# A change to a kernel

A Trainium2 kernel in raw Bass. Each change is traced through the code before it is run; then its result is given, and at the end why.

## The inputs

From the reference program:

~~~python
D_MODEL = 1024
BATCH = 1
SEQ = 512
DEPTH = 2
DEC_BATCH = 8
DEC_SEQ = 1
PAST_LEN = 4096
PAGE_SIZE = 128
D_MIX = 2 * D_MODEL
CONV_WIDTH = 4
CHUNK = 64
NORM_EPS = 1e-6
SSD_WIDTH = D_MIX // 2
SSD_HEAD_DIM = 64
SSD_HEADS = SSD_WIDTH // SSD_HEAD_DIM
SSD_GROUPS = 2
SSD_HPG = SSD_HEADS // SSD_GROUPS
SSD_STATE = 128
SSD_CONV_DIM = SSD_WIDTH + 2 * SSD_GROUPS * SSD_STATE
RET_WIDTH = D_MIX // 4
RET_HEADS = 4
RET_HEAD_DIM = RET_WIDTH // RET_HEADS
ROPE_BASE = 10000.0
LRU_WIDTH = D_MIX // 4
LRU_BLOCKS = 8
LRU_BLOCK_DIM = LRU_WIDTH // LRU_BLOCKS
LRU_C = 8.0
IN_WIDTH = SSD_WIDTH + SSD_CONV_DIM + SSD_HEADS + 4 * RET_WIDTH + 2 * LRU_WIDTH
PEER_KEYS = 128
PEER_EXPERTS = PEER_KEYS * PEER_KEYS
PEER_HEADS = 8
PEER_TOPK = 16
PEER_QUERY_DIM = 256
PEER_HALF = PEER_QUERY_DIM // 2
PEER_TOKEN_BLOCK = 256
kernel_name = 'hymba_ssd_retnet_rglru_peer_step'
~~~

The reference program's inputs, by name, type and shape:

~~~text
x_prompt: float32 [1, 512, 1024]
x_sample: float32 [8, 1, 1024]
state_ssd: float32 [2, 8, 16, 128, 64]
state_ssd_conv: float32 [2, 8, 3, 1536]
state_ret: float32 [2, 8, 4, 128, 128]
state_lru: float32 [2, 8, 512]
state_lru_conv: float32 [2, 8, 3, 512]
norm1_w: float32 [2, 1024]
w_in: float32 [2, 1024, 5648]
ssd_conv_w: float32 [2, 4, 1536]
ssd_conv_b: float32 [2, 1536]
ssd_dt_bias: float32 [2, 16]
ssd_a_log: float32 [2, 16]
ssd_d: float32 [2, 16]
ssd_norm_w: float32 [2, 1024]
lru_conv_w: float32 [2, 4, 512]
lru_conv_b: float32 [2, 512]
lru_wa: float32 [2, 8, 64, 64]
lru_ba: float32 [2, 512]
lru_wi: float32 [2, 8, 64, 64]
lru_bi: float32 [2, 512]
lru_lambda: float32 [2, 512]
w_out: float32 [2, 2048, 1024]
norm2_w: float32 [2, 1024]
peer_wq: float32 [2, 1024, 2048]
peer_keys: float32 [2, 8, 2, 128, 128]
peer_u: float32 [2, 16384, 1024]
peer_v: float32 [2, 16384, 1024]
final_norm_w: float32 [1024]
~~~

## The kernel

This version passes the check below. Parts that the changes do not touch are left out, as marked.

~~~python
from contextlib import ExitStack
import numpy as np
import concourse.bass as bass
from concourse import mybir
F32 = mybir.dt.float32
U32 = mybir.dt.uint32
ACT = mybir.ActivationFunctionType
ALU = mybir.AluOpType
AX = mybir.AxisListType
DEPTH, D, SEQ, NS = 2, 1024, 512, 8
T = SEQ + NS
HALF = T // 2
PAST = 4096
EPS = 1e-6
KT = D // 128
H_SSD, P_SSD, N_SSD = 16, 64, 128
H_RET, D_RET = 4, 128
KEYS, H_PEER, TOPK = 128, 8, 16
HC = 2 * H_PEER
SLOTS = H_PEER * TOPK
CH = 128
NCH = SEQ // CH
XBC, XR, KV, Q, Z, G, GATE = 0, 12, 16, 24, 28, 36, 40
NT = 44
Y_SSD, Y_RET, MIX = 16, 24, 28
UNITS = NT + 16 + 16
# ... lines 27 to 39 stand in the diff
CHEAD = 16
# ... lines 41 to 47 stand in the diff
            return ctx.enter_context(nc.sbuf_tensor(name, shape, F32))
        def sem(name):
            return ctx.enter_context(nc.semaphore(name))
        xT = sb("xT", [128, KT, T])
        hT = sb("hT", [128, KT, T])
        ring = sb("ring", [128, RING, 8, 128])
        C = sb("C", [128, NCST])
        mask = ctx.enter_context(nc.sbuf_tensor("mask", [128, 2, 128], mybir.dt.bfloat16))
# ... lines 56 to 67 left out
        PN = NT * T
        AN = PN + 11360
        AR = sb("AR", [128, AN])
        P = AR[:, 0:PN].rearrange("p (i t) -> p i t", t=T)
        top = [PN]
        def take(shape):
            n = int(np.prod(shape))
            ap = AR[:, top[0]:top[0] + n]
            top[0] += n
            assert top[0] <= AN, (top[0], AN)
            if len(shape) == 2:
                ap = ap.rearrange("p (a b) -> p a b", b=shape[1])
            if len(shape) == 3:
                ap = ap.rearrange("p (a b c) -> p a b c", b=shape[1], c=shape[2])
            return ap
# ... lines 83 to 95 left out
        S = take((H_SSD, P_SSD))
        Sr = take((H_RET, D_RET))
        top[0] = PN
# ... lines 99 to 103 left out
        top[0] = PN
# ... lines 105 to 112 left out
        R_CUM, R_NCUM, R_DT, R_TE = range(4)
        def row(i):
            return (rows_kept[0:H_SSD, i, :] if i < 4 else rows_tmp[0:H_SSD, i - 4, :])
# ... lines 116 to 128 stand in the diff
        i_f = take((HC, TOPK))
        c_top = take((H_PEER, TOPK))
        sel = take((H_PEER, TOPK)).bitcast(U32)
# ... lines 132 to 149 stand in the diff
        def halves(bank):
            return PS[:, bank:bank + 2, 0:HALF]
        def two(ap):
            return ap.rearrange("p (h t) -> p h t", h=2)
        def hs(i):
            return slice(i * HALF, (i + 1) * HALF)
        ld_x, ld_small, ld_keys = sem("ld_x"), sem("ld_small"), sem("ld_keys")
        ld_w = [sem(f"ld_w{i}") for i in range(RING)]
        w_free, pj, pj_free = sem("w_free"), sem("pj"), sem("pj_free")
# ... lines 159 to 161 left out
        conv, act_x, mixin = sem("conv"), sem("act_x"), sem("mixin")
        rot_p, rot_x = sem("rot_p"), sem("rot_x")
# ... lines 164 to 168 left out
        ck_seg, ck_exp, ck_m = sem("ck_seg"), sem("ck_exp"), sem("ck_m")
        ck_y, ck_yr, ck_ye = sem("ck_y"), sem("ck_yr"), sem("ck_ye")
        ck_st, ck_S, st_p = sem("ck_st"), sem("ck_S"), sem("st_p")
        s_t, s_tk = sem("s_t"), sem("s_tk")
        s_rm, s_bc, s_new = sem("s_rm"), sem("s_bc"), sem("s_new")
        s_y, s_ye = sem("s_y"), sem("s_ye")
        ld_s, st_s = ([sem(f"{n}_s{i}") for i in range(RING)] for n in ("ld", "st"))
        yn_y, yn_sq, yn_ss, yn_rt, yn_m = (sem(f"yn_{n}") for n in ("y", "sq", "ss", "rt", "m"))
        yn_g = sem("yn_g")
        lr_p, lr_a, lr_t = sem("lr_p"), sem("lr_a"), sem("lr_t")
# ... lines 179 to 193 stand in the diff
        def apart(eng):
            eng.sem_inc(passed, 1)
        class Order:
            def __init__(self, eng, s):
                self.eng, self.s, self.n, self.settled = eng, s, 0, 0
            def restart(self):
                assert self.settled == self.n
                apart(self.eng)
                self.eng.sem_clear(self.s)
                self.n = self.settled = 0
            def mark(self, ins):
                ins.then_inc(self.s, 1)
                self.n += 1
            def settle(self):
                self.eng.wait_ge(self.s, self.n)
                self.settled = self.n
# ... lines 210 to 231 stand in the diff
                        load_unit(g, s)
                for g in range(G_OUT + 1):
                    for s in range(RING):
                        if g == 0:
                            sp.wait_ge(w_free, freed + NT + s + 1)
                        elif g % 2:
                            sp.wait_ge(w_half, l * KT + (g // 2) * RING + s + 1)
                        else:
                            sp.wait_ge(pj, tiles + (g // 2 - 1) * RING + s + 1)
                        load_unit(G_IN + g, s)
                with sp.Fori(1, 4) as g:
# ... lines 243 to 292 stand in the diff
                pool.wait_ge(act_x, 16 * l + 16 + 1)
                pool.wait_ge(rot_x, 8 * l + 8 + 1)
                pool.wait_ge(dt_r, l + 1)
                apart(pool)
                with pool.Fori(0, NS // RING) as i:
                    for b in range(RING):
                        pool.wait_ge(st_s[b], 32 * (l * (NS // RING) + i) + 1)
# ... lines 300 to 322 left out
                pool.wait_ge(x_mid, KT * l + KT)
                apart(pool)
# ... lines 325 to 335 stand in the diff
        def _(pe):
            mm = pe.matmul
            def sums(src, bank, done, base):
                for k in range(KT):
                    pe.wait_ge(done, base + k + 1)
                    for h in range(2):
                        last = mm(PS[:, bank + h, 0:HALF], ones, src[:, k, hs(h)], start=(k == 0), stop=(k == KT - 1))
                return last
            def unit(l, g, s, b, k0, k1, src, first=True, final=True, normed=None):
                pe.wait_ge(ld_w[s], (l * (UNITS // RING) + g) * 16 + 16)
                for h in range(2):
                    for k in range(8):
                        if normed is not None and h == 0:
                            pe.wait_ge(n_h, normed + k + 1)
                        last = mm(PS[:, 2 * b + h, 0:HALF], ring[:, s, k, :], src[:, k0 + k, hs(h)],
# ... lines 351 to 357 stand in the diff
                pe.wait_ge(pj_free, tile0 + 1)
                for h in range(2):
                    for k in range(KT):
                        if h == 0:
                            pe.wait_ge(n_h, 2 * l * KT + k + 1)
                        last = mm(PS[0:H_SSD, 6 + h, 0:HALF], wd[:, k, :], hT[:, k, hs(h)], start=(k == 0), stop=(k == KT - 1))
# ... lines 364 to 506 left out
                with pe.Fori(0, 2) as g:
# ... lines 508 to 513 left out
                    for s in range(RING):
                        unit(l, NT // RING + 2 * g + 1, s, s, MIX + 8, None, P, first=False).then_inc(pj, 1)
                pe.wait_ge(pj_free, tile0 + NT + 1 + 5 + 2)
                sums(hT, 0, n_sq, (2 * l + 1) * KT).then_inc(n_ss, 1)
                with pe.Fori(0, 4) as g:
# ... lines 519 to 616 stand in the diff
                    act.wait_ge(pj, tile0 + g * RING + s + 2)
                    own.then(A(two(P[:, g * RING + s, :]), halves(2 * (s % 2)), func))
                    act.sem_inc(pj_free, 1)
                    act.sem_inc(w_free, 1)
                    act.sem_inc(done, 1)
# ... lines 622 to 705 left out
                A(two(rs), halves(4), ACT.Sqrt, bias=eps[:, 0:1], scale=1.0 / D).then_inc(yn_rt, 1)
                act.wait_ge(lr_a, 8 * l + 8)
                for i in range(4):
                    A(la[:, i, :], hT[:, i, :], ACT.Exp, scale=c8[:, 4, i:i + 1]).then_inc(lr_t, 1)
                    A(lt[:, i, :], hT[:, i, :], ACT.Tanh, scale=c8[:, 5, i:i + 1]).then_inc(lr_t, 1)
                act.wait_ge(lr_t, 9 * l + 8)
# ... lines 712 to 718 stand in the diff
                with act.Fori(0, 4) as g:
                    own.restart()
                    for s in range(RING):
                        act.wait_ge(pj, tile0 + NT + 9 + g * RING + s + 1)
                        own.then(A(two(qT[:, g * RING + s, :]), halves(2 * (s % 2)), ACT.Copy))
# ... lines 724 to 796 stand in the diff
        def _(dve):
            own = Order(dve, v_seq)
            ts, tt, stt = dve.tensor_scalar, dve.tensor_tensor, dve.scalar_tensor_tensor
            def norm(m, w_col):
                dve.wait_ge(n_rt, m + 1)
                own.then(dve.reciprocal(rs, rs))
                for k in range(KT):
                    stt(hT[:, k, :], xT[:, k, :], w_col[:, k:k + 1], rs, ALU.mult, ALU.mult).then_inc(n_h, 1)
            def log1p_of(e, s, w, acc):
# ... lines 806 to 812 left out
                own.then(stt(acc, acc, 1.0, s, ALU.add, ALU.mult))
            dve.memset(eps[:, :], EPS).then_inc(dt_q, 1)
# ... lines 815 to 821 stand in the diff
                norm(2 * l, col[:, C_N1:C_N1 + 8])
                dve.wait_ge(small_out, l + 1)
# ... lines 824 to 991 left out
                with dve.Fori(0, 2) as g:
                    own.restart()
                    for m in range(RING):
                        dve.wait_ge(pj, tile0 + NT + 1 + g * RING + m + 1)
                        X = two(xT[:, g * RING + m, :])
                        own.then(tt(X, X, halves(2 * m), ALU.add))
                        dve.sem_inc(x_mid, 1)
# ... lines 999 to 1092 stand in the diff
    import concourse.bacc as _bacc
    from concourse.bass_utils import run_bass_kernel_spmd as _run
    i = {k: np.ascontiguousarray(v) for k, v in inputs.items()}
# ... lines 1096 to 1098 left out
    ins = {"x": stream.reshape(T, KT, 128).transpose(2, 1, 0)}
    wi = i["w_in"]
    cut = lambda a, b: wi[:, :, a:b]
# ... lines 1102 to 1104 left out
    units = lambda a: a.reshape(DEPTH, -1, 8, 128, a.shape[2] // 128, 128).transpose(0, 4, 1, 3, 2, 5).reshape(DEPTH, -1, 128, 8, 128)
    out_units = units(i["w_out"]).reshape(DEPTH, 2, 4, 2, 128, 8, 128).swapaxes(2, 3).reshape(DEPTH, 16, 128, 8, 128)
# ... lines 1107 to 1114 stand in the diff
        feat(i["norm1_w"]), feat(i["norm2_w"]),
        convw.reshape(DEPTH, 4, 16, 128).transpose(0, 3, 2, 1).reshape(DEPTH, 128, 64), feat(convb),
# ... lines 1117 to 1119 left out
    cbuf = np.concatenate([i["state_ssd_conv"], i["state_lru_conv"]], axis=3)
# ... lines 1121 to 1142 left out
    cst = np.concatenate([np.cos(ang), np.sin(ang), perm, np.eye(128), mask, dm, gam, te,
                          np.tile(np.arange(128.0)[None], (128, 1)), np.ones((128, 128))], axis=1).astype(np.float32)
    ins["cst"] = np.concatenate([cst, i["final_norm_w"].reshape(KT, 128).T], axis=1)
    outs = {"y": (128, KT, T), "o_ssd_p": (DEPTH, 128, 1024), "o_ret_p": (DEPTH, 128, 512), "o_tail": (DEPTH, 128, 16, 3),
            "o_cbuf": (DEPTH, 128, 16, 3, NS), "o_lru": (DEPTH, 128, 4, 1 + NS),
            "o_ssd_s": (DEPTH, NS, 128, 1024), "o_ret_s": (DEPTH, NS, 128, 512)}
# ... lines 1149 to 1156 stand in the diff
    y = r["y"].transpose(2, 1, 0).reshape(T, D)
    tail = r["o_tail"].transpose(0, 3, 2, 1).reshape(DEPTH, 1, 3, 2048)
# ... lines 1159 to 1167 left out
~~~

## The check

Each version is built for the chip and then run in the instruction-level simulator with its race detector on. The run must end, and the outputs must be finite and agree with the reference within bounds. A version can fail by a data race, a semaphore race, a deadlock, NaN or inf, wrong values, a read of memory that it has not written, or a refusal by the build. The simulator fills memory that was never written with NaN and refuses most reads of bytes that still belong to an earlier tile. The race detector takes semaphore waits and drains, with what follows from them, as order. Queue order serves between TensorE's matmuls and transposes, except in the row-tile case below; on another engine it does not order a compute instruction's write after an earlier compute instruction's read, whatever the distance. It also counts as data races, when nothing orders them, two engines on one PSUM bank and 32-partition quadrant, reads included; two matmuls from different row tiles of one tiling mode into one bank and quadrant; and two Pool instructions in which different Q7 cores both read or both write the same 16 partitions, the cores being counted from each operand's start partition. A wait on an engine's compute instruction covers its earlier compute instructions. Most reads of SBUF or PSUM bytes last written under another tensor's name are refused, padding included.

## Change 1, to the kernel above

~~~diff
--- before.py
+++ after.py
@@ -27,13 +27,15 @@
 RING = 4
 TILES_L = 1 + NT + 8 + 16
 TT = T // 5
-NB, BT = 13, T // 13
-QUADS = BT // 4
-GRP = 4
-NG = KEYS // GRP
-EARLY = NG // 2
-TILE_PAIR = 2 * (BT // 4)
-AB = BT
+NBLK = T // TT
+NBUF = 8
+GRP = 2
+NG = SLOTS // GRP
+EXPERTS = KEYS * KEYS
+ND = 4
+STEPS = 73
+EXP_AT = 76
+ROWS_AT = 32
 C_N1, C_N2, C_CW, C_CB, C_D, C_NW, C_BA, C_BI, C_LAM, NCOL = 0, 8, 16, 80, 96, 104, 112, 116, 120, 124
 K_COS, K_SIN, K_PERM, K_ID, K_MASK, K_DM, K_GAM, K_TE, K_IOTA, K_ONE, K_FW, NCST = np.cumsum(
     [0, T, T, 128, 128, 128, 4 * CH, 4 * CH, 4, 128, 128, 8]).tolist()
@@ -41,7 +43,7 @@
 GAMMA_CH = [float((1.0 - 2.0 ** (-5 - h)) ** CH) for h in range(H_RET)]
 GAMMA = [float(1.0 - 2.0 ** (-5 - h)) for h in range(H_RET)]
 SCALE = D_RET ** -0.5
-def decoder_step(nc, x, w, wdt, keys, u_tab, v_tab, cols, heads, cbuf, h0, wblk, s_ssd, s_ret, cst, gates, early,
+def decoder_step(nc, x, w, wdt, keys, uv_tab, cols, heads, cbuf, h0, wblk, s_ssd, s_ret, cst,
                  y, o_ssd_p, o_ret_p, o_tail, o_cbuf, o_lru, o_ssd_s, o_ret_s):
     with ExitStack() as ctx:
         def sb(name, shape):
@@ -116,13 +118,8 @@
         top[0] = PN + T
         rr, la, lt = (take((4, T)) for _ in range(3))
         top[0] = 0
-        U = [take((8, GRP * 128)) for _ in range(2)]
-        gh = take((2, T))
-        gijT = take((3, T))
-        PEER = top[0]
         qT = take((HC, T))
         kT = take((HC, KEYS))
-        qs = take((HC, TT))
         s_sb = take((HC, KEYS))
         s_top = take((HC, TOPK))
         i_u = take((HC, TOPK)).bitcast(U32)
@@ -132,18 +129,19 @@
         j_u = take((2, SLOTS)).bitcast(U32)
         j_f = take((2, SLOTS))
         gsum = take((2, H_PEER))
-        gij = take((3, SLOTS))
-        oh = take((SLOTS, TOPK))
+        pick = take((2, SLOTS))
+        gate = [take((SLOTS,)) for _ in range(2)]
+        idx = [take((SLOTS,)).bitcast(U32) for _ in range(2)]
         cand = take((H_PEER, TOPK * TOPK))
-        top[0] = PEER
-        stage = [take((KEYS, BT)) for _ in range(2)]
-        Ah = take((AB, 128))
-        Bh = take((AB, 128))
-        top[0] = PEER
-        V = [take((GRP, D)) for _ in range(2)]
-        gt = [take((NB, GRP * BT)) for _ in range(2)]
-        W = [take((GRP, T)) for _ in range(2)]
-        ga = [take((GRP, T)) for _ in range(2)]
+        oh = cand.rearrange("p h (k j) -> p (h k) j", j=TOPK)
+        hx = [take((D,)) for _ in range(2)]
+        y_tok = take((D,))
+        dg = [take((TT,)) for _ in range(ND)]
+        dots = take((SLOTS,))
+        act_d = take((SLOTS,))
+        cf = take((SLOTS,))
+        row_buf = [take((2, D)) for _ in range(NBUF - 2)]
+        row_buf += [ring[:, 2 * i:2 * i + 2, :, :].rearrange("p a b c -> p a (b c)") for i in range(2)]
         PS = ctx.enter_context(nc.psum_tensor("PS", [128, 8, 512], F32))
         ident, ones = C[:, K_ID:K_ID + 128], C[:, K_ONE:K_ONE + 128]
         iota = C[:, K_IOTA:K_IOTA + 128]
@@ -179,15 +177,12 @@
         lr_q, lr_r, lr_h = sem("lr_q"), sem("lr_r"), sem("lr_h")
         states_out, small_out = sem("states_out"), sem("small_out")
         x_mid, st_small = sem("x_mid"), sem("st_small")
-        q_in, q_cp, q_s, q_sc = sem("q_in"), sem("q_cp"), sem("q_s"), sem("q_sc")
-        q_sm, q_ex, q_g = sem("q_sm"), sem("q_ex"), sem("q_g")
-        q_tp, q_tr = sem("q_tp"), sem("q_tr")
-        q_free = sem("q_free")
-        g_ab, g_mm, g_cp = sem("g_ab"), sem("g_mm"), sem("g_cp")
-        g_out = [sem("g_out0"), sem("g_out1")]
-        ld_u, ld_v, ld_g = ([sem(f"ld_{n}{i}") for i in range(2)] for n in "uvg")
-        m_h, m_gelu, m_w, m_y, m_acc = (sem(f"m_{n}") for n in ("h", "gelu", "w", "y", "acc"))
-        a_out, ld_a = [sem("a_out0"), sem("a_out1")], [sem("ld_a0"), sem("ld_a1")]
+        q_in, q_s, q_sc = sem("q_in"), sem("q_s"), sem("q_sc")
+        q_sm, q_ex, q_idx = sem("q_sm"), sem("q_ex"), sem("q_idx")
+        x_tp, x_cp = sem("x_tp"), sem("x_cp")
+        ld_row = [sem(f"ld_row{i}") for i in range(NBUF)]
+        e_dot, e_act, e_cf, e_dg, e_mm = (sem(f"e_{n}") for n in ("dot", "act", "cf", "dg", "mm"))
+        y_cp, y_tp, m_acc = sem("y_cp"), sem("y_tp"), sem("m_acc")
         st_y = sem("st_y")
         passed = sem("passed")
         v_seq, a_seq = sem("v_seq"), sem("a_seq")
@@ -210,22 +205,21 @@
             def then(self, ins):
                 self.mark(ins)
                 self.settle()
-        H0, W0, Y0, GE0, ACC0, G0 = 2 * GRP, 2 * GRP, 2 * KT, 2, KT, AB // 4
         block = ctx.enter_context(nc.Block())
         @block.sync
         def _(sp):
             sp.dma_start(xT[:, :, :], x).then_inc(ld_x, 16)
             sp.dma_start(C[:, :], cst).then_inc(ld_x, 16)
-            for s, n in ((w_free, RING), (pj_free, 2), (m_h, H0), (m_w, W0), (m_y, Y0), (m_gelu, GE0), (m_acc, ACC0),
-                         (g_mm, G0), (g_cp, 2)):
+            for s, n in ((w_free, RING), (pj_free, 2)):
                 sp.sem_inc(s, n)
-            for s in (small_out, states_out, ck_seg, ck_S, ck_ye, ck_st, ck_m, s_new, s_ye, s_bc, act_x, rot_x, q_s, q_sc, q_g, q_tp, q_tr,
-                      *st_s, *g_out, *a_out):
+            for s in (small_out, states_out, ck_seg, ck_S, ck_ye, ck_st, ck_m, s_new, s_ye, s_bc, act_x, rot_x, *st_s):
                 sp.sem_inc(s, 1)
-            with sp.Fori(0, DEPTH) as l:
+            for l in range(DEPTH):
                 def load_unit(g, s):
                     sp.dma_start(ring[:, s, :, :], w[l, g * RING + s]).then_inc(ld_w[s], 16)
                 G_IN, G_OUT, freed, tiles = NT // RING, 4, (NT + 16) * l, l * TILES_L + NT + 1
+                if l > 0:
+                    sp.wait_ge(e_mm, l * NBLK * SLOTS)
                 with sp.Fori(0, G_IN) as g:
                     for s in range(RING):
                         sp.wait_ge(w_free, freed + g * RING + s + 1)
@@ -243,50 +237,15 @@
                     for s in range(RING):
                         sp.wait_ge(w_free, freed + NT + g * RING + s + 1)
                         load_unit(g + G_IN + G_OUT, s)
-                def load_u(j, n, b):
-                    sp.wait_ge(m_h, n * GRP + H0 - GRP)
-                    sp.dma_start(U[b], u_tab[l, j]).then_inc(ld_u[b], 16)
-                def load_gates_v(j, n, b):
-                    sp.wait_ge(m_w, n * GRP + W0 - GRP)
-                    sp.dma_start(gt[b], gates[:, :, bass.ds(j * GRP * BT, GRP * BT)].rearrange("n p c -> p n c")).then_inc(ld_g[b], 16)
-                    sp.wait_ge(m_y, n * KT + Y0 - KT)
-                    sp.dma_start(V[b], v_tab[l, j]).then_inc(ld_v[b], 16)
-                n0 = l * NG
-                load_u(0, n0, 0)
-                load_u(1, n0 + 1, 1)
-                with sp.Fori(0, EARLY // 2) as i:
-                    for b in range(2):
-                        for e in range(GRP):
-                            sp.wait_ge(m_gelu, (n0 + i * 2 + b) * GRP + e + 1 + GE0)
-                            sp.dma_start(early[i * 2 + b, :, e * T:(e + 1) * T], gh[:, e % 2, :]).then_inc(a_out[e % 2], 16)
-                        load_u(i * 2 + b + 2, n0 + i * 2 + b + 2, b)
-                sp.wait_ge(g_out[0], 16 * 7 * (l + 1) + 1)
-                apart(sp)
-                sp.wait_ge(g_out[1], 16 * 6 * (l + 1) + 1)
-                apart(sp)
-                with sp.Fori(0, (NG - EARLY) // 2 - 1) as i:
-                    for b in range(2):
-                        load_gates_v(i * 2 + b + EARLY, n0 + i * 2 + b, b)
-                        load_u(i * 2 + b + EARLY + 2, n0 + i * 2 + b + EARLY + 2, b)
-                for b in range(2):
-                    load_gates_v(NG - 2 + b, n0 + NG - EARLY - 2 + b, b)
-                for b in range(2):
-                    sp.wait_ge(a_out[b], 16 * 2 * EARLY * (l + 1) + 1)
-                    apart(sp)
-                with sp.Fori(0, EARLY // 2) as i:
-                    for b in range(2):
-                        n = n0 + NG - EARLY + i * 2 + b
-                        sp.wait_ge(m_w, n * GRP + W0 - GRP)
-                        sp.dma_start(ga[b].rearrange("p e t -> p (e t)"), early[i * 2 + b]).then_inc(ld_a[b], 16)
-                        load_gates_v(i * 2 + b, n, b)
             sp.wait_ge(n_h, KT * (2 * DEPTH + 1))
             sp.dma_start(y, hT[:, :, :]).then_inc(st_y, 16)
             sp.wait_ge(st_y, 16)
         @block.gpsimd
         def _(pool):
-            with pool.Fori(0, DEPTH) as l:
-                pool.wait_ge(m_acc, l * NG * KT + ACC0)
-                apart(pool)
+            for l in range(DEPTH):
+                if l > 0:
+                    pool.wait_ge(m_acc, 2 * NBLK * l)
+                    apart(pool)
                 for dst, src in ((col[:, :], cols[l]), (head[:, :], heads[l]), (cb[:, :, :, :], cbuf[l]),
                                  (lru0[:, :, :], h0[l]), (blk[:, :, :], wblk[l]), (wd[:, :, :], wdt[l])):
                     pool.dma_start(dst, src).then_inc(ld_small, 16)
@@ -325,11 +284,18 @@
                 pool.dma_start(kT, keys[l]).then_inc(ld_keys, 16)
                 pool.wait_ge(st_small, 48 * l + 48)
                 pool.sem_inc(small_out, 1)
-                pool.wait_ge(q_in, HC * l + HC)
-                apart(pool)
-                with pool.Fori(1, 5) as t:
-                    pool.wait_ge(q_s, l * 5 + t + 1)
-                    pool.tensor_copy(qs, qT.rearrange("p h (t c) -> p h t c", c=TT)[:, :, t, :]).then_inc(q_cp, 1)
+                for t in range(NBLK):
+                    n = l * NBLK + t
+                    pool.wait_ge(q_idx, n + 1)
+                    for s in range(SLOTS):
+                        b, g = s % NBUF, n * SLOTS + s
+                        if g >= NBUF:
+                            pool.wait_ge(e_mm, g - NBUF + 1)
+                        elif s < 2:
+                            pool.wait_ge(w_free, (l + 1) * (NT + 16) + RING)
+                        pool.indirect_dma_start(
+                            row_buf[b][0:TT].rearrange("p a d -> p (a d)"), None,
+                            uv_tab, bass.IndirectOffsetOnAxis(idx[t % 2][0:TT, s:s + 1], 0)).then_inc(ld_row[b], 16)
             pool.wait_ge(st_p, 32 * DEPTH)
             pool.wait_ge(st_small, 48 * DEPTH)
         @block.tensor
@@ -351,7 +317,7 @@
                                   start=(first and k == 0), stop=(final and k == 7), skip_group_check=True)
                 return last
             pe.wait_ge(ld_x, 32)
-            with pe.Fori(0, DEPTH) as l:
+            for l in range(DEPTH):
                 tile0 = l * TILES_L
                 sums(hT, 0, n_sq, 2 * l * KT).then_inc(n_ss, 1)
                 pe.wait_ge(ld_small, 96 * l + 96)
@@ -519,98 +485,68 @@
                     for s in range(RING):
                         pe.wait_ge(pj_free, tile0 + NT + 9 + g * RING + s + 1)
                         unit(l, NT // RING + 4 + g, s, s % 2, 0, 8, hT, normed=(2 * l + 1) * KT if s == 0 else None).then_inc(pj, 1)
-                def scores(n, transposed):
-                    pe.wait_ge(q_cp, n + 1)
-                    pe.wait_ge(q_sc, n + 1)
-                    pe.wait_ge(q_tr, transposed + 1)
+                def scores(t):
+                    n = l * NBLK + t
+                    pe.wait_ge(q_sc, n)
                     for j in range(HC):
-                        last = mm(PS[0:TT, 4 + j // 4, (j % 4) * KEYS:(j % 4 + 1) * KEYS], qs[:, j, :], kT[:, j, :], start=True, stop=True)
+                        last = mm(PS[0:TT, 4 + j // 4, (j % 4) * KEYS:(j % 4 + 1) * KEYS], qT[:, j, t * TT:(t + 1) * TT], kT[:, j, :],
+                                  start=True, stop=True)
                     last.then_inc(q_s, 1)
-                def product(n, b, e):
-                    pe.wait_ge(m_gelu, n * GRP + e + GE0 - 1)
-                    for h in range(2):
-                        for k in range(KT):
-                            last = mm(PS[:, 2 * (e % 2) + h, 0:HALF], U[b][:, k, e * 128:(e + 1) * 128],
-                                      hT[:, k, hs(h)], start=(k == 0), stop=(k == KT - 1))
-                    last.then_inc(m_h, 1)
-                def products(n, b, loads):
-                    pe.wait_ge(ld_u[b], 16 * loads)
-                    for e in range(GRP):
-                        product(n, b, e)
-                def choice(t, more):
-                    n = l * 5 + t
-                    products(l * NG + t * 2, 0, l * (NG // 2) + t + 1)
-                    if more:
-                        scores(n + 1, n)
-                    products(l * NG + t * 2 + 1, 1, l * (NG // 2) + t + 1)
-                    pe.wait_ge(q_g, n + 1 + 1)
-                    if more:
-                        pe.wait_ge(q_sc, n + 2 + 1)
-                    for j in range(3):
-                        last = pe.transpose(PS[:, 4, j * TT:(j + 1) * TT], gij[0:TT, j, :], C[0:TT, K_ID:K_ID + TT])
-                    last.then_inc(q_tp, 1)
+                def token_rows(t):
+                    n = l * NBLK + t
+                    if n > 0:
+                        pe.wait_ge(x_cp, n)
+                    if n > 1:
+                        pe.wait_ge(m_acc, 2 * (n - 1))
+                    for k in range(KT):
+                        last = pe.transpose(PS[0:TT, 2 + k // 4, (k % 4) * 128:(k % 4 + 1) * 128], hT[:, k, t * TT:(t + 1) * TT], ident)
+                    last.then_inc(x_tp, 1)
+                def feature_rows(t):
+                    n = l * NBLK + t
+                    pe.wait_ge(y_cp, n + 1)
+                    if t < NBLK - 1:
+                        pe.wait_ge(x_cp, n + 2)
+                    for k in range(KT):
+                        last = pe.transpose(PS[:, 2 + k // 4, (k % 4) * TT:(k % 4 + 1) * TT], y_tok[0:TT, k * 128:(k + 1) * 128], C[0:TT, K_ID:K_ID + TT])
+                    last.then_inc(y_tp, 1)
                 pe.wait_ge(ld_keys, 16 * l + 16)
+                pe.wait_ge(q_in, HC * l + HC)
                 pe.wait_ge(pj_free, tile0 + TILES_L + 2)
-                scores(l * 5, l * 5)
-                with pe.Fori(0, 4) as t:
-                    choice(t, True)
-                choice(4, False)
-                def gate_quad(n, q):
-                    pe.wait_ge(g_cp, n + q + 1)
-                    pe.wait_ge(g_ab, (n + q) * 8 + 8)
-                    for r in range(4):
-                        s = (4 * q + r) % AB
-                        last = mm(PS[:, 5 + q % 2, r * KEYS:(r + 1) * KEYS], Bh[:, s, :], Ah[:, s, :], start=True, stop=True)
-                    last.then_inc(g_mm, 1)
-                with pe.Fori(0, NB // 4) as i:
-                    for b in range(2):
-                        pe.wait_ge(ld_u[b], 16 * (l * (NG // 2) + i + 6))
-                        for e in range(GRP):
-                            product(l * NG + i * 2 + 10 + b, b, e)
-                            for q in range(e * TILE_PAIR // GRP, (e + 1) * TILE_PAIR // GRP):
-                                gate_quad(l * NB * QUADS + (i * 2 + b) * TILE_PAIR, q)
-                for q in range(QUADS):
-                    gate_quad(l * NB * QUADS + (NB - 1) * QUADS, q)
-                pe.wait_ge(g_cp, NB * QUADS * (l + 1) + 2)
-                def results(n, b, loads):
-                    pe.wait_ge(ld_v[b], 16 * loads)
-                    pe.wait_ge(m_w, n * GRP + GRP + W0)
-                    for d in range(KT):
-                        pe.wait_ge(m_acc, n * KT + d + ACC0 - 1)
+                scores(0)
+                token_rows(0)
+                for t in range(NBLK):
+                    if t < NBLK - 1:
+                        scores(t + 1)
+                    if t > 0:
+                        feature_rows(t - 1)
+                    for s in range(SLOTS):
+                        g = (l * NBLK + t) * SLOTS + s
+                        if s == ROWS_AT and t < NBLK - 1:
+                            token_rows(t + 1)
+                        pe.wait_ge(e_dg, g + 1)
                         for h in range(2):
-                            for e in range(GRP):
-                                last = mm(PS[:, 4 + 2 * (d % 2) + h, 0:HALF], V[b][:, e, d * 128:(d + 1) * 128],
-                                          W[b][:, e, hs(h)], start=(e == 0), stop=(e == GRP - 1))
-                        last.then_inc(m_y, 1)
-                u0, v0, ld0 = l * NG + EARLY, l * NG, l * (NG // 2)
-                LATE = NG - EARLY
-                products(u0, 0, ld0 + EARLY // 2 + 1)
-                with pe.Fori(0, LATE // 2 - 1) as i:
-                    products(u0 + i * 2 + 1, 1, ld0 + EARLY // 2 + i + 1)
-                    results(v0 + i * 2, 0, ld0 + i + 1)
-                    products(u0 + i * 2 + 2, 0, ld0 + EARLY // 2 + i + 2)
-                    results(v0 + i * 2 + 1, 1, ld0 + i + 1)
-                products(u0 + LATE - 1, 1, ld0 + NG // 2)
-                with pe.Fori(0, EARLY // 2 + 1) as i:
-                    for b in range(2):
-                        results(v0 + LATE - 2 + i * 2 + b, b, ld0 + LATE // 2 + i)
+                            last = mm(PS[0:TT, h, :], dg[s % ND][0:TT, :], row_buf[s % NBUF][0:TT, 1, h * 512:(h + 1) * 512],
+                                      start=(s == 0), stop=(s == SLOTS - 1))
+                        last.then_inc(e_mm, 1)
+                feature_rows(NBLK - 1)
             sums(hT, 0, n_sq, 2 * DEPTH * KT).then_inc(n_ss, 1)
         @block.scalar
         def _(act):
             A = act.activation
             own = Order(act, a_seq)
-            def norm(m, ready, base):
+            def norm(m, ready, base, step):
                 for k in range(KT):
-                    act.wait_ge(ready, base + k + 1)
+                    if base + k * step > 0:
+                        act.wait_ge(ready, base + k * step)
                     A(hT[:, k, :], xT[:, k, :], ACT.Square).then_inc(n_sq, 1)
                 act.wait_ge(n_ss, m + 1)
                 A(two(rs), halves(0), ACT.Sqrt, bias=eps[:, 0:1], scale=1.0 / D).then_inc(n_rt, 1)
             act.wait_ge(ld_x, 32)
             act.wait_ge(dt_q, 1)
-            with act.Fori(0, DEPTH) as l:
+            for l in range(DEPTH):
                 own.restart()
                 tile0 = l * TILES_L
-                norm(2 * l, m_acc, l * NG * KT + ACC0 - KT)
+                norm(2 * l, m_acc, 2 * NBLK * l, 0)
                 act.wait_ge(pj, tile0 + 1)
                 A(two(dtr[0:H_SSD, :]), PS[0:H_SSD, 6:8, 0:HALF], ACT.Copy).then_inc(dt_raw, 1)
                 def take_tile(g, s, func, done):
@@ -712,7 +648,7 @@
                 A(hT[:, 0:4, :], lt, ACT.Identity, bias=C[:, K_ONE:K_ONE + 1]).then_inc(lr_t, 1)
                 act.wait_ge(lr_q, l + 1)
                 A(lt, lt, ACT.Sqrt).then_inc(lr_r, 1)
-                norm(2 * l + 1, x_mid, KT * l)
+                norm(2 * l + 1, x_mid, KT * l + 1, 1)
                 for b in range(RING):
                     act.wait_ge(st_s[b], 32 * (NS // RING) * (l + 1) + 1)
                 apart(act)
@@ -724,73 +660,53 @@
                         act.sem_inc(pj_free, 1)
                         act.sem_inc(w_free, 1)
                         act.sem_inc(q_in, 1)
-                def early_gelu(j, e):
-                    n = l * NG + j
-                    act.wait_ge(m_h, n * GRP + e + 1 + H0)
-                    act.wait_ge(a_out[e % 2], 16 * (2 * (l * EARLY + j) + e // 2) + 1)
-                    A(two(gh[:, e % 2, :]), halves(2 * (e % 2)), ACT.Gelu).then_inc(m_gelu, 1)
-                def take_scores(n):
-                    act.wait_ge(q_s, n + 1 + 1)
+                def take_scores(t):
+                    n = l * NBLK + t
+                    act.wait_ge(q_s, n + 1)
                     A(s_sb[0:TT, :, :].rearrange("p a b -> p (a b)"), PS[0:TT, 4:8, :].rearrange("p a b -> p (a b)"), ACT.Copy).then_inc(q_sc, 1)
-                def choice(t, more):
-                    n = l * 5 + t
-                    for e in range(GRP):
-                        early_gelu(t * 2, e)
-                    if more:
-                        act.wait_ge(q_free, n + 1)
-                        take_scores(n + 1)
-                    for e in range(2):
-                        early_gelu(t * 2 + 1, e)
+                def take_tokens(t):
+                    n = l * NBLK + t
+                    act.wait_ge(x_tp, n + 1)
+                    A(hx[t % 2][0:TT, :], PS[0:TT, 2:4, :].rearrange("p a b -> p (a b)"), ACT.Copy).then_inc(x_cp, 1)
+                def take_results(t):
+                    n = l * NBLK + t
+                    act.wait_ge(e_mm, (n + 1) * SLOTS)
+                    A(y_tok[0:TT, :], PS[0:TT, 0:2, :].rearrange("p a b -> p (a b)"), ACT.Copy).then_inc(y_cp, 1)
+                def gate_exps(t):
+                    n = l * NBLK + t
                     act.wait_ge(q_sm, n + 1)
-                    A(gij[0:TT, 0, :], gij[0:TT, 0, :], ACT.Exp).then_inc(q_ex, 1)
-                    for e in range(2, GRP):
-                        early_gelu(t * 2 + 1, e)
-                    act.wait_ge(q_tp, n + 1 + 1)
-                    o = gijT[:, :, 4 * TT:T] if not more else gijT.rearrange("p a (t c) -> p a t c", c=TT)[:, :, t, :]
-                    A(o, PS[:, 4, 0:3 * TT].rearrange("p (a c) -> p a c", a=3), ACT.Copy).then_inc(q_tr, 1)
-                act.wait_ge(q_in, HC * (l + 1))
-                A(qs, qT[:, :, 0:TT], ACT.Copy).then_inc(q_cp, 1)
-                take_scores(l * 5)
-                with act.Fori(0, 4) as t:
-                    choice(t, True)
-                choice(4, False)
-                def gate_quad(n, q, b):
-                    act.wait_ge(g_mm, n + q + 1 + G0)
-                    o = 4 * (q % QUADS)
-                    A(stage[b][:, :, o:o + 4].rearrange("p k t -> p t k"),
-                      PS[:, 5 + q % 2, :].rearrange("p (t k) -> p t k", k=KEYS), ACT.Copy).then_inc(g_cp, 1)
-                def store_gates(n, blk_i, b):
-                    act.wait_ge(g_cp, n + 2)
-                    act.dma_start(gates[blk_i], stage[b].rearrange("p k t -> p (k t)")).then_inc(g_out[b], 16)
-                with act.Fori(0, NB // 4) as i:
-                    for b in range(2):
-                        n = l * NB * QUADS + (i * 2 + b) * TILE_PAIR
-                        for e in range(GRP):
-                            early_gelu(i * 2 + 10 + b, e)
-                            for q in range(e * TILE_PAIR // GRP, (e + 1) * TILE_PAIR // GRP):
-                                if q == 0:
-                                    act.wait_ge(g_out[0], 16 * (7 * l + i * 2 + b) + 1)
-                                if q == QUADS:
-                                    act.wait_ge(g_out[1], 16 * (6 * l + i * 2 + b) + 1)
-                                gate_quad(n, q, q // QUADS)
-                                if q % QUADS == QUADS - 1:
-                                    store_gates(n + q + 1, (i * 2 + b) * 2 + q // QUADS, q // QUADS)
-                n = l * NB * QUADS + (NB - 1) * QUADS
-                act.wait_ge(g_out[0], 16 * (7 * l + 6) + 1)
-                for q in range(QUADS):
-                    gate_quad(n, q, 0)
-                store_gates(n + QUADS, NB - 1, 0)
-                for b in range(2):
-                    act.wait_ge(g_out[b], 16 * (7, 6)[b] * (l + 1) + 1)
-                    apart(act)
-                    act.wait_ge(a_out[b], 16 * 2 * EARLY * (l + 1) + 1)
-                    apart(act)
-                with act.Fori(0, NG - EARLY) as i:
-                    for e in range(GRP):
-                        act.wait_ge(m_h, (l * NG + EARLY + i) * GRP + e + 1 + H0)
-                        act.wait_ge(m_w, (l * NG + i) * GRP + e + W0 - 1)
-                        A(two(gh[:, e % 2, :]), halves(2 * (e % 2)), ACT.Gelu).then_inc(m_gelu, 1)
-            norm(2 * DEPTH, m_acc, DEPTH * NG * KT + ACC0 - KT)
+                    A(gate[t % 2][0:TT, :], gate[t % 2][0:TT, :], ACT.Exp).then_inc(q_ex, 1)
+                def gelus(t, i):
+                    g = (l * NBLK + t) * NG + i
+                    act.wait_ge(e_dot, (g + 1) * GRP)
+                    A(act_d[0:TT, i * GRP:(i + 1) * GRP], dots[0:TT, i * GRP:(i + 1) * GRP], ACT.Gelu).then_inc(e_act, 1)
+                def diagonals(t, i):
+                    g = (l * NBLK + t) * NG + i
+                    act.wait_ge(e_cf, g + 1)
+                    for r in range(GRP):
+                        s = i * GRP + r
+                        if g * GRP + r >= ND:
+                            act.wait_ge(e_mm, g * GRP + r - ND + 1)
+                        A(dg[s % ND][0:TT, :], C[0:TT, K_ID:K_ID + TT], ACT.Copy, scale=cf[0:TT, s:s + 1]).then_inc(e_dg, 1)
+                take_scores(0)
+                take_tokens(0)
+                gate_exps(0)
+                for t in range(NBLK):
+                    if t < NBLK - 1:
+                        take_scores(t + 1)
+                    if t > 0:
+                        take_results(t - 1)
+                    gelus(t, 0)
+                    for i in range(1, NG):
+                        if i == EXP_AT // GRP and t < NBLK - 1:
+                            gate_exps(t + 1)
+                        gelus(t, i)
+                        diagonals(t, i - 1)
+                        if i == ROWS_AT // GRP + 2 and t < NBLK - 1:
+                            take_tokens(t + 1)
+                    diagonals(t, NG - 1)
+                take_results(NBLK - 1)
+            norm(2 * DEPTH, m_acc, 2 * NBLK * DEPTH, 0)
             for b in range(RING):
                 act.wait_ge(st_s[b], 32 * DEPTH * (NS // RING) + 1)
         @block.vector
@@ -815,7 +731,7 @@
             dve.wait_ge(ld_x, 32)
             dve.tensor_copy(mask[:, 0, :], ident)
             dve.tensor_copy(mask[:, 1, :], C[:, K_MASK:K_MASK + CH])
-            with dve.Fori(0, DEPTH) as l:
+            for l in range(DEPTH):
                 own.restart()
                 tile0 = l * TILES_L
                 dve.wait_ge(ld_small, 96 * l + 96)
@@ -999,94 +915,99 @@
                         dve.sem_inc(pj_free, 1)
                 own.restart()
                 norm(2 * l + 1, col[:, C_N2:C_N2 + 8])
-                with dve.Fori(0, 5) as t:
-                    own.restart()
-                    n = l * 5 + t
-                    R = slice(0, TT)
-                    def top16(vals, rows, out, idx):
-                        for half in range(2):
-                            o = slice(8 * half, 8 * half + 8)
-                            for i in range(rows):
-                                own.mark(dve.max(out[R, i, o], vals[R, i, :]))
-                            own.settle()
-                            for i in range(rows):
-                                own.mark(dve.max_index(idx[R, i, o], out[R, i, o], vals[R, i, :]))
-                            own.settle()
-                            if half == 0:
-                                for i in range(rows):
-                                    own.mark(dve.match_replace(vals[R, i, :], out[R, i, o], vals[R, i, :], -3.0e38))
-                                own.settle()
-                    dve.wait_ge(q_sc, n + 1 + 1)
-                    apart(dve)
-                    top16(s_sb, HC, s_top, i_u)
-                    dve.sem_inc(q_free, 1)
-                    own.mark(dve.tensor_copy(i_f[R], i_u[R]))
-                    pair = s_top[R].rearrange("p (h c) j -> p h c j", c=2)
-                    c4 = cand[R].rearrange("p h (a b) -> p h a b", b=TOPK)
-                    shape = [TT, H_PEER, TOPK, TOPK]
-                    own.then(tt(c4, pair[:, :, 0, :].unsqueeze(3).to_broadcast(shape), pair[:, :, 1, :].unsqueeze(2).to_broadcast(shape), ALU.add))
-                    top16(cand, H_PEER, c_top, sel)
-                    sel1 = sel[R].rearrange("p h k -> p (h k)")
-                    own.mark(ts(j_u[R, 0, :], sel1, 4, None, ALU.logical_shift_right))
-                    own.mark(ts(j_u[R, 1, :], sel1, 15, None, ALU.bitwise_and))
-                    dve.wait_ge(q_tp, n + 1)
-                    own.then(tt(gij[R, 0, :].rearrange("p (h k) -> p h k", k=TOPK), c_top[R],
-                                c_top[R, :, 0:1].to_broadcast([TT, H_PEER, TOPK]), ALU.subtract))
-                    dve.sem_inc(q_sm, 1)
-                    own.then(dve.tensor_copy(j_f[R], j_u[R]))
-                    for side in range(2):
-                        own.then(tt(oh[R], C[R, K_IOTA:K_IOTA + TOPK].unsqueeze(1).to_broadcast([TT, SLOTS, TOPK]),
-                                    j_f[R, side, :].unsqueeze(2).to_broadcast([TT, SLOTS, TOPK]), ALU.is_equal))
+                own.restart()
+                R = slice(0, TT)
+                grid = [TT, H_PEER, TOPK, TOPK]
+                pair = s_top[R].rearrange("p (h c) j -> p h c j", c=2)
+                def top_part(vals, rows, out, ids, part):
+                    half, what = (0, 0, 0, 1, 1)[part], ("max", "find", "drop", "max", "find")[part]
+                    o = slice(8 * half, 8 * half + 8)
+                    for i in rows:
+                        if what == "max":
+                            own.mark(dve.max(out[R, i, o], vals[R, i, :]))
+                        elif what == "find":
+                            own.mark(dve.max_index(ids[R, i, o], out[R, i, o], vals[R, i, :]))
+                        else:
+                            own.mark(dve.match_replace(vals[R, i, :], out[R, i, o], vals[R, i, :], -3.0e38))
+                def select(side):
+                    return i_f[R].rearrange("p (h c) j -> p h c j", c=2)[:, :, side, :].unsqueeze(2).to_broadcast(grid)
+                def choose(t, step):
+                    n = l * NBLK + t
+                    own.settle()
+                    if step == 0:
+                        dve.wait_ge(q_sc, n + 1)
+                    if step < 40:
+                        top_part(s_sb, range(2 * (step % 8), 2 * (step % 8) + 2), s_top, i_u, step // 8)
+                    elif step == 40:
+                        own.mark(dve.tensor_copy(i_f[R], i_u[R]))
+                        own.mark(tt(cand[R].rearrange("p h (a b) -> p h a b", b=TOPK), pair[:, :, 0, :].unsqueeze(3).to_broadcast(grid),
+                                    pair[:, :, 1, :].unsqueeze(2).to_broadcast(grid), ALU.add))
+                    elif step < 61:
+                        i = (step - 41) % 4
+                        top_part(cand, range(2 * i, 2 * i + 2), c_top, sel, (step - 41) // 4)
+                    elif step == 61:
+                        sel1 = sel[R].rearrange("p h k -> p (h k)")
+                        own.mark(ts(j_u[R, 0, :], sel1, 4, None, ALU.logical_shift_right))
+                        own.mark(ts(j_u[R, 1, :], sel1, 15, None, ALU.bitwise_and))
+                        tt(gate[t % 2][R].rearrange("p (h k) -> p h k", k=TOPK), c_top[R],
+                           c_top[R, :, 0:1].to_broadcast([TT, H_PEER, TOPK]), ALU.subtract).then_inc(q_sm, 1)
+                    elif step == 62:
+                        own.mark(dve.tensor_copy(j_f[R], j_u[R]))
+                    elif step < 69:
+                        side, what = (step - 63) // 3, (step - 63) % 3
                         oh4 = oh[R].rearrange("p (h k) j -> p h k j", k=TOPK)
-                        own.then(tt(oh4, oh4, i_f[R].rearrange("p (h c) j -> p h c j", c=2)[:, :, side, :].unsqueeze(2).to_broadcast(shape), ALU.mult))
-                        own.then(dve.tensor_reduce(gij[R, 1 + side, :].unsqueeze(2), oh[R], AX.X, ALU.add))
-                    dve.wait_ge(q_ex, n + 1)
-                    g3 = gij[R, 0, :].rearrange("p (h k) -> p h k", k=TOPK)
-                    own.then(dve.tensor_reduce(gsum[R, 0, :].unsqueeze(2), g3, AX.X, ALU.add))
-                    own.then(dve.reciprocal(gsum[R, 1, :], gsum[R, 0, :]))
-                    tt(g3, g3, gsum[R, 1, :].unsqueeze(2).to_broadcast([TT, H_PEER, TOPK]), ALU.mult).then_inc(q_g, 1)
-                dve.wait_ge(q_tr, 5 * l + 5 + 1)
-                own.restart()
-                with dve.Fori(0, T // AB) as i:
-                    for s in range(AB):
-                        if s % 4 == 0:
-                            dve.wait_ge(g_mm, (l * (T // AB) + i) * (AB // 4) + s // 4 + 1)
-                        t = bass.ds(i * AB + s, 1)
-                        ts(Ah[:, s, :], iota, gijT[:, 1, t], gijT[:, 0, t], ALU.is_equal, ALU.mult).then_inc(g_ab, 1)
-                        ts(Bh[:, s, :], iota, gijT[:, 2, t], None, ALU.is_equal).then_inc(g_ab, 1)
-                def gating(n, b, loads, early_loads=None):
-                    dve.wait_ge(ld_g[b], 16 * loads)
-                    if early_loads is not None:
-                        dve.wait_ge(ld_a[b], 16 * early_loads)
-                    dve.wait_ge(m_y, n * KT + Y0 - KT)
-                    for e in range(GRP):
-                        if early_loads is None:
-                            dve.wait_ge(m_gelu, (n + EARLY) * GRP + e + 1 + GE0)
-                        g = gh[:, e % 2, :] if early_loads is None else ga[b][:, e, :]
-                        tt(W[b][:, e, :].rearrange("p (n c) -> p n c", c=BT), g.rearrange("p (n c) -> p n c", c=BT),
-                           gt[b][:, :, e * BT:(e + 1) * BT], ALU.mult).then_inc(m_w, 1)
-                def adding(n):
-                    for d in range(KT):
-                        dve.wait_ge(m_y, n * KT + d + 1 + Y0)
-                        X = two(xT[:, d, :])
-                        tt(X, X, halves(4 + 2 * (d % 2)), ALU.add).then_inc(m_acc, 1)
-                n0, ld0 = l * NG, l * (NG // 2)
-                LATE = NG - EARLY
-                gating(n0, 0, ld0 + 1)
-                with dve.Fori(0, LATE // 2 - 1) as i:
-                    gating(n0 + i * 2 + 1, 1, ld0 + i + 1)
-                    adding(n0 + i * 2)
-                    gating(n0 + i * 2 + 2, 0, ld0 + i + 2)
-                    adding(n0 + i * 2 + 1)
-                gating(n0 + LATE - 1, 1, ld0 + LATE // 2)
-                adding(n0 + LATE - 2)
-                with dve.Fori(0, EARLY // 2) as i:
-                    for b in range(2):
-                        n = n0 + LATE + i * 2 + b
-                        gating(n, b, ld0 + LATE // 2 + i + 1, l * (EARLY // 2) + i + 1)
-                        adding(n - 1)
-                adding(n0 + NG - 1)
-                dve.wait_ge(m_acc, KT * NG * (l + 1) + ACC0)
+                        if what == 0:
+                            own.mark(tt(oh[R], C[R, K_IOTA:K_IOTA + TOPK].unsqueeze(1).to_broadcast([TT, SLOTS, TOPK]),
+                                        j_f[R, side, :].unsqueeze(2).to_broadcast([TT, SLOTS, TOPK]), ALU.is_equal))
+                        elif what == 1:
+                            own.mark(tt(oh4, oh4, select(side), ALU.mult))
+                        else:
+                            own.mark(dve.tensor_reduce(pick[R, side, :].unsqueeze(2), oh[R], AX.X, ALU.add))
+                    elif step == 69:
+                        own.mark(ts(pick[R, 0, :], pick[R, 0, :], float(KEYS), float(l * EXPERTS), ALU.mult, ALU.add))
+                    elif step == 70:
+                        tt(idx[t % 2][R, :], pick[R, 0, :], pick[R, 1, :], ALU.add).then_inc(q_idx, 1)
+                        dve.wait_ge(q_ex, n + 1)
+                        own.mark(dve.tensor_reduce(gsum[R, 0, :].unsqueeze(2), gate[t % 2][R].rearrange("p (h k) -> p h k", k=TOPK), AX.X, ALU.add))
+                    elif step == 71:
+                        own.mark(dve.reciprocal(gsum[R, 1, :], gsum[R, 0, :]))
+                    elif step == 72:
+                        g3 = gate[t % 2][R].rearrange("p (h k) -> p h k", k=TOPK)
+                        own.mark(tt(g3, g3, gsum[R, 1, :].unsqueeze(2).to_broadcast([TT, H_PEER, TOPK]), ALU.mult))
+                def dot(t, s):
+                    g = (l * NBLK + t) * SLOTS + s
+                    dve.wait_ge(ld_row[s % NBUF], 16 * (g // NBUF + 1))
+                    u = row_buf[s % NBUF][R, 0, :]
+                    dve.tensor_tensor_reduce(u, u, hx[t % 2][R, :], 1.0, 0.0, ALU.mult, ALU.add, dots[R, s:s + 1]).then_inc(e_dot, 1)
+                def coefficients(t, i):
+                    g = (l * NBLK + t) * NG + i
+                    dve.wait_ge(e_act, g + 1)
+                    o = slice(i * GRP, (i + 1) * GRP)
+                    tt(cf[R, o], act_d[R, o], gate[t % 2][R, o], ALU.mult).then_inc(e_cf, 1)
+                def add_results(t):
+                    n = l * NBLK + t
+                    dve.wait_ge(y_tp, n + 1)
+                    for i in range(2):
+                        X = xT[:, 4 * i:4 * i + 4, t * TT:(t + 1) * TT]
+                        tt(X, X, PS[:, 2 + i, 0:4 * TT].rearrange("p (k c) -> p k c", c=TT), ALU.add).then_inc(m_acc, 1)
+                for step in range(STEPS):
+                    choose(0, step)
+                for t in range(NBLK):
+                    own.settle()
+                    dve.wait_ge(x_cp, l * NBLK + t + 1)
+                    for i in range(NG):
+                        for r in range(GRP):
+                            dot(t, i * GRP + r)
+                        if i > 0:
+                            coefficients(t, i - 1)
+                        if i == 4 and t > 0:
+                            add_results(t - 1)
+                        for step in range(max(i - 6, 0) * GRP, max(i - 5, 0) * GRP):
+                            if t < NBLK - 1 and step < STEPS:
+                                choose(t + 1, step)
+                    coefficients(t, NG - 1)
+                add_results(NBLK - 1)
+                dve.wait_ge(m_acc, 2 * NBLK * (l + 1))
             own.restart()
             norm(2 * DEPTH, C[:, K_FW:K_FW + 8])
 def kernel(**inputs):
@@ -1107,8 +1028,7 @@
     ins["w"] = np.concatenate([units(w_main), out_units, units(i["peer_wq"])], axis=1)
     ins["wdt"] = cut(2560, 2576).reshape(DEPTH, 8, 128, 16).transpose(0, 2, 1, 3)
     ins["keys"] = i["peer_keys"].reshape(DEPTH, HC, KEYS, 128).transpose(0, 3, 1, 2)
-    ins["u_tab"] = i["peer_u"].reshape(DEPTH, NG, GRP * 128, 8, 128).transpose(0, 1, 4, 3, 2)
-    ins["v_tab"] = i["peer_v"].reshape(DEPTH, NG, GRP, 128, D).transpose(0, 1, 3, 2, 4)
+    ins["uv_tab"] = np.concatenate([i["peer_u"], i["peer_v"]], axis=2).reshape(DEPTH * EXPERTS, 2 * D)
     convw = np.concatenate([i["ssd_conv_w"], i["lru_conv_w"]], axis=2)
     convb = np.concatenate([i["ssd_conv_b"], i["lru_conv_b"]], axis=1)
     ins["cols"] = np.concatenate([
@@ -1149,8 +1069,6 @@
     nc = _bacc.Bacc("TRN2", target_bir_lowering=False, num_devices=1)
     ins = {n: np.ascontiguousarray(a, dtype=np.float32) for n, a in ins.items()}
     args = {n: nc.dram_tensor(n, a.shape, F32, kind="ExternalInput").ap() for n, a in ins.items()}
-    args["gates"] = nc.dram_tensor("gates", (NB, 128, KEYS * BT), F32, kind="Internal").ap()
-    args["early"] = nc.dram_tensor("early", (EARLY, 128, GRP * T), F32, kind="Internal").ap()
     args |= {n: nc.dram_tensor(n, s, F32, kind="ExternalOutput").ap() for n, s in outs.items()}
     decoder_step(nc, **args)
     r = _run(nc, [ins], core_ids=[0]).results[0]
~~~

### Trace

1. Hunks in order.
 - Constants: NBLK = 520/104 = 5, NBUF 8, GRP 2, NG 64, ND 4.
 - Signature: `uv_tab` replaces `u_tab`, `v_tab`, `gates`, `early`.
 - Arena `AR`: new layout of qT, kT, chooser scratch, `hx`, `y_tok`, `dg`, `row_buf` (two of them in `ring`).
 - Semaphores: old q_/g_/m_/a_ ones go; q_idx, x_tp, x_cp, ld_row[8], e_*, y_cp, y_tp come.
 - SP: presets cut, `l` unrolled, wait on `e_mm` before layer 1's weights.
 - Pool: indirect row gathers.
 - PE: scores in banks 4-7, token and feature transposes in 2-3, weighted sums in 0-1.
 - ACT: `norm` gains `step`; copies, exp, gelu, diagonals.
 - DVE: chooser in 73 steps, dots, coefficients, result adds.
 - Host: `uv_tab` built; two DRAM tensors dropped.

2. Space. AR holds 44·520 + 11360 = 34240 floats. Sum: qT 8320, kT 10368, s_sb 12416, s_top/i_u/i_f 13184, c_top/sel 13440, j_u/j_f 13952, gsum 13968, pick 14224, gate 14480, idx 14736, cand 16784, hx 18832, y_tok 19856, dg 20272, three rows 20656, six row buffers 32944. That is 1296 floats (5184 bytes) under the limit, and `take` accepts a one-dimensional shape. The semaphore count falls by more than it grows.

3. Is the ring guard on the wrong buffers? The ring views are row_buf[6] and [7], yet `elif s < 2: pool.wait_ge(w_free, ...)` fires at s = 0 and 1. Pool issues slots 6 and 7 after those waits, so they cover them. The value is 64 for l = 0: preset 4 plus 44 + 16 increments. In layer 1, g = 640 ≥ 8 takes the other arm and has no w_free wait. There `q_idx` follows `q_sc`, which follows `q_s`, a PE instruction after every query unit. The ring is free by that chain.

4. Gather ring and semaphores. Slot g waits `e_mm` ≥ g-7, so the matmul of slot g-8 has ended. That matmul follows e_dg, e_cf, e_act and e_dot, and the dot waited for the old row. One DMA per ld_row semaphore is in flight, and `16 * (g // NBUF + 1)` is exact: g = 0 needs 16, g = 8 needs 32, g = 1279 needs 2560. The Trainium skill's DMA page asks for one semaphore per in-flight slot, and this has it. Its last dimension is contiguous: destination [104, 2048], source rows 2048 wide.

5. Row index. Step 69 gives pick0·128 + l·16384 and step 70 adds pick1 into uint32: at most 32767, within 32768 rows and exact in fp32. idx[t%2] is rewritten for t+2 during block t+1. By then the dots of block t have waited for each ld_row, so the gathers have read their indices.

6. Chooser. Steps 0-39: five parts by eight pairs of the 16 lists. Steps 41-60: five parts by four pairs of heads. `choose` settles before every step. `oh` aliases `cand`; step 63 writes it after the last find has settled. Unmarked step 61 reads c_top; `q_ex`, waited for at step 70, follows q_sm, so c_top's next write is ordered. Unmarked step 70 reads pick; later ld_row waits follow q_idx. In a block, i = 6..42 covers steps 0..72. `restart` asserts settled == n; block 4 begins with `own.settle()` and adds no mark, so the assert holds.

7. s_sb: ACT's `take_scores(t+1)` overwrites it at block t's start. Before that ACT ran `gate_exps(t)`, which waits for q_sm of step 61, after all steps on s_sb. For t = 0, `gate_exps(0)` precedes `take_scores(1)`. Closed.

8. gate: DVE step 61 in block t writes the copy that coefficients of t-1 read. A DVE write after a DVE read needs a wait. `add_results(t - 1)` at i = 4 waits y_tp, which follows y_cp, then all e_mm of t-1, then e_cf; step 61 comes at i = 36. Ordered.

9. PSUM banks 2-3. Before `token_rows(t+1)`, add_results(t-1) must have read: n = n_t + 1 waits `m_acc` ≥ 2·n_t, exactly that. `feature_rows(t-1)` waits x_cp ≥ n_t + 1, so take_tokens(t) is done. The last feature_rows(4) skips the x_cp wait, but y_cp there follows all of block 4's matmuls, whose dots come after add_results(3) on DVE. A wait on an engine's compute instruction covers its earlier compute instructions, so no bank conflict is left.

10. Banks 0-1 and 4-7. Slot 0 of block t starts a new sum after feature_rows(t-1) waited y_cp, so ACT has read the old sum. `start=(s == 0)` clears bits per bank, as the Trainium skill's PSUM page has it; the transposes in other banks leave them alone. scores(t+1) waits q_sc ≥ n_t + 1. For n = 0 this is `pe.wait_ge(q_sc, 0)`. Is that legal? The language's own memcpy example waits for `i*32` with i = 0, so it simply passes.

11. Deadlock at the couplings. At i = 18 ACT waits x_tp(t+1); it has already made diagonals 0..16, slots 0..33, plus group 17's, to slot 35. The last needs e_mm of slot 31, issued before `token_rows` at s = 32. PE there waits m_acc from DVE i = 4, well past. At i = 38 ACT waits q_sm from DVE i = 36, which needs only gelu group 35. At DVE i = 41 q_ex is needed; coefficients(40) already required ACT past i = 38. At block t's start ACT's take_scores needs only scores(t+1), which PE issues before feature_rows waits y_cp. No cycle.

12. Other reuse. dg[s%4] waits e_mm for s-4. cf is rewritten after e_act of the next block, which ACT issues after the old diagonals. act_d is rewritten after e_dot that follows the old coefficients. hx[(t+1)%2] is written after ACT waited for block t's e_dot, after all t-1 dots. y_tok is rewritten after a whole later block of matmuls. Operands: two SBUF inputs of each DVE op start at partition 0, matmul output is 104 × 512 in one bank, and DMA touches no PSUM.

13. Layer change. m_acc reaches 10 then 20; `norm(2 * l, m_acc, 2 * NBLK * l, 0)`, the Pool wait and the final norm match. x_mid with base KT·l + 1 and step 1 gives the old values. SP waits e_mm = 640 before reloading the ring.

14. Values. diag(cf)ᵀ times v rows sums gate·gelu(u·x)·v per token, and the feature transpose returns [128, 104] pieces into `xT[:, 4i:4i+4, block]`. The gate is normalised at step 72, settled before coefficients.

15. Much of the use of the arena's older occupants (conv inputs under qT, state scratch under the row buffers, now up to float 32944) is in left-out lines, as are stores from them. The visible waits on x_mid, st_s and st_small precede the reuse, but st_p's ordering is not printed.

16. Weighing. No printed line breaks an order, a count or a shape. The riskiest new access is the gather into row buffers, two of them in `ring`; `pool.wait_ge(e_mm, g - NBUF + 1)`, SP's wait on `e_mm` and, for the first gathers into `ring`, the `w_free` wait and the `q_idx` chain of step 3 close it. The residue is unseen arena occupants and the form of the two new instructions. The forecast is a pass.

Verdict before the run: it passes the check (chance of passing: 81 in 100).

### Result

The version passed the check.

## Why change 1 passed

A near version deadlocked:

~~~text
DeadlockException: Deadlock detected!
simulate(): machine quiescent with 55 timeline(s) still parked — deadlock:
  core 0 I-1023: parked on SemWait { wait: SyncWait { sync_type: semaphore, id: 194, ant_name: Some("e_mm"), wait_mode: sem_ge_imm, wait_value: Some(129), wait_reg: None }, receive_overhead_ns: 8 }
  core 0 I-13593: parked on SemWait { wait: SyncWait { sync_type: semaphore, id: 180, ant_name: Some("x_tp"), wait_mode: sem_ge_imm, wait_value: Some(3), wait_reg: None }, receive_overhead_ns: 8 }
[cut]
~~~

From that version to this one:

~~~diff
--- before.py
+++ after.py
@@ -36,4 +36,5 @@
 STEPS = 73
 EXP_AT = 76
+ROWS_AT = 32
 C_N1, C_N2, C_CW, C_CB, C_D, C_NW, C_BA, C_BI, C_LAM, NCOL = 0, 8, 16, 80, 96, 104, 112, 116, 120, 124
 K_COS, K_SIN, K_PERM, K_ID, K_MASK, K_DM, K_GAM, K_TE, K_IOTA, K_ONE, K_FW, NCST = np.cumsum(
@@ -519,8 +520,8 @@
                     if t > 0:
                         feature_rows(t - 1)
-                    if t < NBLK - 1:
-                        token_rows(t + 1)
                     for s in range(SLOTS):
                         g = (l * NBLK + t) * SLOTS + s
+                        if s == ROWS_AT and t < NBLK - 1:
+                            token_rows(t + 1)
                         pe.wait_ge(e_dg, g + 1)
                         for h in range(2):
@@ -696,6 +697,4 @@
                     if t > 0:
                         take_results(t - 1)
-                    if t < NBLK - 1:
-                        take_tokens(t + 1)
                     gelus(t, 0)
                     for i in range(1, NG):
@@ -704,4 +703,6 @@
                         gelus(t, i)
                         diagonals(t, i - 1)
+                        if i == ROWS_AT // GRP + 2 and t < NBLK - 1:
+                            take_tokens(t + 1)
                     diagonals(t, NG - 1)
                 take_results(NBLK - 1)
~~~

The tightest point is the token transpose for the next block. `token_rows(t + 1)` waits `m_acc` for the adds of block t-1, and DVE makes those at `i == 4`, after dots of slots 8 and 9 and after `coefficients(t, 3)`. Those need ACT's gelus and, through `e_mm, g - NBUF + 1`, the matmuls of slots 0 and 1.

`if s == ROWS_AT and t < NBLK - 1:` puts the PE wait before slot 32, and `if i == ROWS_AT // GRP + 2` puts ACT's copy at i = 18, when slots up to 35 have diagonals. By then nothing needed for `add_results(t - 1)` is queued behind either wait.

In the near version both stood at the start of the block. The message has ACT's wait `x_tp` ≥ 3, which is `take_tokens(2)` in block 1, before `gelus(1, 0)`. `token_rows(2)` would wait `m_acc` ≥ 2; DVE likely sits at `e_act` ≥ 65 in `coefficients(1, 0)` (cut from the message). `e_mm` ≥ 129 is Pool's wait for slot 8 of block 1, needing the first matmul of that block, queued behind `token_rows(2)`.

The rule comes from the code and message: an in-order queue stalls all behind a wait. Moving ACT's copy alone would still block, since slot 8's dot needs that matmul (not run).

On a chip. No chip run of this version is shown, and a pass in the simulator leaves that open.

The trace in hindsight. The forecast was right. Step 11 decided it: it recounted the coupling that broke the near version, with i = 18, slot 35 and slot 31 correct. One phrase there is false: q_sm "needs only gelu group 35". DVE at i = 36 also makes dots of slots 72 and 73, whose rows need `e_mm` of slots 64 and 65; ACT at i = 38 has made diagonals through group 36 (slot 73), so the conclusion stands. Step 9 is too wide where it says that the dots of all of block 4's matmuls come after `add_results(3)`: at `i == 4` the dots of slots 0 to 9 have already been issued, and only those from slot 10 on follow it; `y_cp` also covers those later slots, so its conclusion stands too. Step 15 rested on left-out lines about older arena occupants and `st_p`; the pass settles that doubt, and the form of the gather and of `tensor_tensor_reduce`, for the checker only.

To carry over. When work for the next block is issued early on two in-order queues, follow each wait back through every engine and check that nothing it needs is queued behind it, counting the buffer depth (here `NBUF` rows and `ND` diagonals).
